# A change to a kernel

A Trainium2 kernel in raw Bass. Each change is traced through the code before it is run; then its result is given, and at the end why.

## The inputs

From the reference program:

~~~python
D_MODEL = 1024
BATCH = 1
SEQ = 2048
DEPTH = 1
CHUNK = 64
EXPAND = 2
D_MIX = EXPAND * D_MODEL
D_ATTN = D_MIX // 2
D_RET = D_MIX - D_ATTN
ATT_HEAD_DIM = 64
ATT_HEADS = D_ATTN // ATT_HEAD_DIM
ATT_KV_HEADS = 4
ATT_GROUP = ATT_HEADS // ATT_KV_HEADS
WINDOW = 128
WINDOW_CHUNKS = WINDOW // CHUNK
RET_HEADS = 8
RET_V_DIM = D_RET // RET_HEADS
RET_QK_DIM = RET_V_DIM // 2
EPS = 1e-6
SPLIT_SIZES = (
    D_ATTN,
    ATT_KV_HEADS * ATT_HEAD_DIM,
    ATT_KV_HEADS * ATT_HEAD_DIM,
    D_ATTN,
    RET_HEADS * RET_QK_DIM,
    RET_HEADS * RET_QK_DIM,
    D_RET,
    D_RET,
)
D_IN_PROJ = sum(SPLIT_SIZES)
SPLIT_POINTS = tuple(sum(SPLIT_SIZES[:i + 1]) for i in range(len(SPLIT_SIZES) - 1))
kernel_name = "hybrid_swa_retention_block"
_drawn_inputs = setup_inputs
def setup_inputs(seed: int = 0) -> dict:
    key = jax.random.key(seed)
    ks = jax.random.split(key, 8)
    f32 = jnp.float32
    x = jax.random.normal(ks[0], (BATCH, SEQ, D_MODEL), f32)
    norm_gain = 1.0 + 0.02 * jax.random.normal(ks[1], (D_MODEL,), f32)
    w_in = jax.random.normal(ks[2], (D_MODEL, D_IN_PROJ), f32) * D_MODEL ** -0.5
    q_norm_gain = 1.0 + 0.02 * jax.random.normal(ks[3], (ATT_HEAD_DIM,), f32)
    k_norm_gain = 1.0 + 0.02 * jax.random.normal(ks[4], (ATT_HEAD_DIM,), f32)
    sink_logits = 0.5 * jax.random.normal(ks[5], (ATT_HEADS,), f32)
    ret_norm_gain = 1.0 + 0.02 * jax.random.normal(ks[6], (D_RET,), f32)
    w_out = jax.random.normal(ks[7], (D_MIX, D_MODEL), f32) * D_MIX ** -0.5
    return {"x": x, "norm_gain": norm_gain, "w_in": w_in, "q_norm_gain": q_norm_gain,
            "k_norm_gain": k_norm_gain, "sink_logits": sink_logits,
            "ret_norm_gain": ret_norm_gain, "w_out": w_out}
def setup_inputs(seed=0):
    import zlib
    import numpy as np
    out = dict(_drawn_inputs(seed))
    spreads = {}
    factors = {'norm_gain': 3.077,
     'q_norm_gain': 8.0,
     'k_norm_gain': 8.0,
     'sink_logits': 8.0,
     'ret_norm_gain': 7.063}
    for name, (base, spread) in spreads.items():
        noise = np.random.default_rng([zlib.crc32(name.encode()), seed]).standard_normal(out[name].shape)
        drawn = base * np.exp(spread * noise) if base else spread * noise
        out[name] = __import__('jax').numpy.asarray(drawn.astype(out[name].dtype))
    for name, factor in factors.items():
        out[name] = (out[name] * factor).astype(out[name].dtype)
    return out
~~~

## The kernel

This version passes the check below. Parts that the changes do not touch are left out, as marked.

~~~python
from contextlib import ExitStack
import concourse.bass as bass
from concourse import mybir
F32 = mybir.dt.float32
F32R = mybir.dt.float32r
ALU = mybir.AluOpType
ACT = mybir.ActivationFunctionType
AX = mybir.AxisListType
P = 128
SEQ, DM = 2048, 1024
CHUNK = 64
HD = 64
HEADS, KVH = 16, 4
RET_HEADS, RV = 8, 128
EPS = 1e-6
BLK = 512
NB = SEQ // BLK
NT = BLK // P
KT = DM // P
NU = KVH
C_AQ, C_AK, C_AV, C_AG, C_RQ, C_RK, C_RV, C_RG = 0, 1024, 1280, 1536, 2560, 3072, 3584, 4608
D_ATTN = 1024
J_QKV, J_AG, J_RQ, J_RK, J_RVG, J_OUT, JOBS = 0, 4, 6, 7, 8, 12, 20
W_SUBS = 8
W_PANELS = 4
W_WIDTH = [384, 512, 512, 512]
W_DMAS = [3, 3, 2, 1]
STEPS = {
    3: [("TQ", 0)], 4: [("TQ", 1)], 5: [("TQ", 2), ("S", 0)], 6: [("TQ", 3), ("S", 1)],
    7: [("PT", 0), ("S", 2)], 8: [("PT", 1), ("PV", 0), ("S", 3)],
    9: [("PT", 2), ("PV", 1), ("A", 0)],
    10: [("PT", 3), ("PV", 2), ("I", 0), ("A", 1)],
    11: [("PV", 3), ("I", 1), ("A", 2)],
    12: [("MT", 0), ("I", 2), ("A", 3)],
    13: [("MT", 1)], 14: [("I", 3)], 15: [("MT", 2)], 17: [("MT", 3)],
}
X_STEPS = {14: 0, 15: 1, 18: 2, 20: 3}
STAGES = 4
CREDIT_JOB, CREDIT_ACC, CREDIT_SAVE, CREDIT_UPD, CREDIT_WL, CREDIT_STORE = JOBS, 2 * NT, 1, NT, 32, 64
def nth(n, per_unit, j):
    return n * per_unit + (j + 1)
def build(nc, x, norm_gain, w_in, q_gain, k_gain, sinks, ret_gain, w_out, c_bias0, c_bias, c_ret, c_ident, out):
    w_in_v = w_in.rearrange("(k p) n -> p k n", p=P)
    w_out_v = w_out.rearrange("(k p) n -> p k n", p=P)
    sinks_v = sinks.rearrange("(h a) -> a h", a=2)
    with ExitStack() as ctx:
        def sb(name, shape, dt=F32):
            return ctx.enter_context(nc.sbuf_tensor(name, shape, dt))
        def pb(name):
            return ctx.enter_context(nc.psum_tensor(name, [P, 512], F32))
        def sem(name):
            return ctx.enter_context(nc.semaphore(name))
# ... lines 53 to 57 left out
        mxH, mxL = sb("mxH", [P, 4, BLK], F32R), sb("mxL", [P, 4, BLK], F32R)
        gate = sb("gate", [P, 2 * BLK])
        sx = sb("sx", [P, 2 * BLK])
        th = sb("th", [P, BLK])
# ... lines 62 to 74 left out
        mixr = sb("mixr", [P, 2, P])
# ... lines 76 to 78 left out
        ss, ms, rstd = sb("ss", [P, 5]), sb("ms", [P, 5]), sb("rstd", [P, 5])
        mhalf = sb("mhalf", [P, 8])
        rqH, rqL = sb("rqH", [P, 2, BLK], F32R), sb("rqL", [P, 2, BLK], F32R)
        rkH, rkL = sb("rkH", [P, BLK], F32R), sb("rkL", [P, BLK], F32R)
        kr = sb("kr", [P, BLK])
        rv = sb("rv", [P, 2, 2, 2, RV], F32R)
        gg = sb("gg", [P, 2, 2 * RV])
        kwr, kwH, kwL = sb("kwr", [P, P]), sb("kwH", [P, P], F32R), sb("kwL", [P, P], F32R)
        amr, aH, aL = sb("amr", [P, 2 * P]), sb("aH", [P, 2 * P], F32R), sb("aL", [P, 2 * P], F32R)
        rst = sb("rst", [P, NU, RV])
        rcur, rHL = sb("rcur", [P, RV]), sb("rHL", [P, 2, RV], F32R)
        oraw, mr = sb("oraw", [P, 2, RV]), sb("mr", [P, 2, RV])
        st, mv, ve, grs = sb("st", [P, 2, 6]), sb("mv", [P, 2, 2]), sb("ve", [P, 2]), sb("grs", [P, 2])
        cret = sb("cret", [P, 513])
        cD, cwq, cwk, cg = cret[:, 0:256], cret[:, 256:384], cret[:, 384:512], cret[:, 512:513]
        gain = sb("gain", [P, 2 * RV])
# ... lines 95 to 98 left out
        jb = [pb("jb0"), pb("jb1")]
        tr, ptb, ob, ab = pb("tr"), pb("ptb"), pb("ob"), pb("ab")
        s2 = ctx.enter_context(nc.psum_tensor("s2", [P, 1024], F32))
        sbk, ro = s2[:, 0:512], s2[:, 512:1024]
        s_parts = s2[:, :].rearrange("p (c r h k) -> p c r h k", c=2, r=2, h=2)
        names = """s_ident s_gains s_mhalf s_zero s_x0 s_x1 s_xsq s_xms s_xr s_xn s_xT s_xH s_xL s_accin s_store
            s_w0 s_w1 s_w2 s_w3 s_wh s_wl s_job s_cattn s_cret s_raw s_sq s_voh s_ms s_rstd s_qn s_tq s_tqh s_tql
            s_s s_x s_nm s_exp s_pn s_pt s_pth s_ptl s_pv s_obc s_mixr s_mixh s_mixl s_agt s_gate
            s_qpr s_rqh s_rql s_rkh s_rkl s_rvt s_rvg s_kw s_kwh s_kwl s_a s_am s_ah s_al
            s_i s_rupd s_oh s_oc s_rh s_rl s_rcur s_var s_grs s_mr s_mt s_mth s_mtl s_acc s_nsink s_carin s_carry
            s_dve""".split()
        S = {name: sem(name) for name in names}
        s_x = [S["s_x0"], S["s_x1"]]
        s_w = [S["s_w0"], S["s_w1"], S["s_w2"], S["s_w3"]]
        ro_parts = ro[:, :].rearrange("p (a h e) -> p a h e", a=2, h=2)
        xbanks = ((ptb, ob), (sbk, ab))
        block = ctx.enter_context(nc.Block())
        @block.sync
        def _(sp):
            def panel(n, u, p):
                for c in range(4):
                    sp.wait_ge(S["s_wl"], nth(n, 32, 8 * (p - 1) + 2 * c + 1) + CREDIT_WL)
                    dst, done = stage[:, c], s_w[c]
                    if p < 3:
                        strips = (((0, 256, C_AQ), (256, 64, C_AK), (320, 64, C_AV)),
                                  ((0, 256, C_AG), (256, 128, C_RQ), (384, 128, C_RK)),
                                  ((0, 256, C_RV), (256, 256, C_RG)))[p]
                        for at, w, col in strips:
                            sp.dma_start(dst[:, :, at:at + w],
                                         w_in_v[:, 2 * c:2 * c + 2, bass.ds(u * w + col, w)]).then_inc(done, 16)
                    else:
                        base = (c % 2) * KT
                        sp.dma_start(dst[:, :, :], w_out_v[:, bass.ds(u * 2 + base, 2),
                                                           (c // 2) * 512:(c // 2 + 1) * 512]).then_inc(done, 16)
            def x_tile(b, t, first=False):
                if t >= 2:
                    sp.wait_ge(S["s_xT"], nth(b, 4, t - 2))
                elif not first:
                    sp.wait_ge(S[("s_tq", "s_pt")[t]], b * NU * NT)
                sp.dma_start(xbuf[t % 2], x[0, bass.ds(b * BLK + t * P, P), :]).then_inc(s_x[t % 2], 16)
            def rest(b, u, first=False, x_next=False):
                n = b * NU + u
                sp.wait_ge(S["s_carry"], n + 1)
                sp.dma_start(bias[:, 0:256], c_bias0[b, u]).then_inc(S["s_cattn"], 16)
                sp.dma_start(bias[:, 256:512], c_bias[u]).then_inc(S["s_cattn"], 16)
                for a in range(2):
                    sp.dma_start(sink[a * 64:a * 64 + 64, :],
                                 sinks_v[a, bass.ds(u * 2, 2)].partition_broadcast(64),
                                 allow_slow_non_contiguous=True).then_inc(S["s_cattn"], 16)
                sp.wait_ge(S["s_var"], 4 * n + CREDIT_UPD)
                sp.dma_start(cret[:, :], c_ret[u]).then_inc(S["s_cret"], 16)
                sp.dma_start(gain[:, :], ret_gain[bass.ds(u * 256, 256)].partition_broadcast(P)).then_inc(S["s_cret"], 16)
                panel(n, u, 1)
                if first:
                    sp.wait_ge(S["s_store"], 64 * b + 64)
                    sp.dma_start(acc[:, :, :], x[0, bass.ds(b * BLK, BLK), :].rearrange("(t p) d -> p t d", p=P)
                                 ).then_inc(S["s_accin"], 16)
# ... lines 156 to 159 left out
            def store(b):
                for t in range(NT):
                    sp.wait_ge(S["s_acc"], b * 32 + (24 + 2 * (t + 1) + CREDIT_ACC))
                    sp.dma_start(out[0, bass.ds(b * BLK + t * P, P), :], acc[:, t]).then_inc(S["s_store"], 16)
            def units(b, x_next):
                rest(b, 0, first=True)
                panel(b * NU + 1, 1, 0)
                with sp.Fori(1, NU - 1) as u:
                    rest(b, u)
                    panel(b * NU + u + 1, u + 1, 0)
                rest(b, NU - 1, x_next=x_next)
# ... lines 171 to 183 left out
            store(NB - 1)
            sp.wait_ge(S["s_store"], 64 * (NB + 1))
        @block.gpsimd
        def _(pool):
            pool.memset(mhalf[:, :], -0.5).then_inc(S["s_mhalf"], 1)
            pool.sem_inc(S["s_wl"], CREDIT_WL)
            pool.wait_ge(S["s_mhalf"], 1)
            def wl(n, p, subs):
                for s in subs:
                    pool.wait_ge(S["s_wh"], nth(n, 32, 8 * p + s))
                    w = W_WIDTH[p]
                    pool.tensor_tensor(wL[p % 2][:, s, 0:w], stage[:, s // 2, s % 2, 0:w],
                                       wH[p % 2][:, s, 0:w].bitcast(F32), ALU.subtract).then_inc(S["s_wl"], 1)
            def rpow(n, t):
                pool.wait_ge(S["s_ms"], nth(n, 4, t))
                pool.tensor_tensor(rstd[:, :], ms[:, :], mhalf[:, 0:5], ALU.pow).then_inc(S["s_rstd"], 1)
            def gpow(n, t):
                pool.wait_ge(S["s_var"], nth(n, 4, t) + CREDIT_UPD)
                pool.tensor_tensor(grs[:, :], ve[:, :], mhalf[:, 0:2], ALU.pow).then_inc(S["s_grs"], 1)
            def xpow(b, t):
                pool.wait_ge(S["s_xms"], nth(b, 4, t))
                pool.tensor_tensor(xr[:, :], xms[:, :], mhalf[:, 0:1], ALU.pow).then_inc(S["s_xr"], 1)
            def unit(b, u, nxt, x_next):
                n = b * NU + u
                rpow(n, 0); wl(n, 1, (0, 1, 2))
                rpow(n, 1); wl(n, 1, (3, 4, 5))
                rpow(n, 2); wl(n, 1, (6, 7))
                rpow(n, 3); wl(n, 2, range(8))
                wl(n, 3, range(0, 6))
                gpow(n, 0); wl(n, 3, (6, 7))
                x = lambda t: xpow(b + 1, t) if x_next else None
                w = lambda *subs: wl(n + 1, 0, subs) if nxt else None
                gpow(n, 1); x(0)
                gpow(n, 2); x(1); w(0, 1)
                gpow(n, 3); w(2, 3); w(4, 5); x(2); w(6, 7); x(3)
            for t in range(NT):
                xpow(0, t)
                wl(0, 0, (2 * t, 2 * t + 1))
            with pool.Fori(0, NB - 1) as b:
                with pool.Fori(0, NU - 1) as u:
                    unit(b, u, True, False)
                unit(b, NU - 1, True, True)
            with pool.Fori(0, NU - 1) as u:
                unit(NB - 1, u, True, False)
            unit(NB - 1, NU - 1, False, False)
        @block.scalar
        def _(act):
# ... lines 231 to 233 left out
            for half in range(2):
                rows = slice(half * HD, half * HD + HD)
                act.dma_start(qkg[rows, 0:1], q_gain.rearrange("(d o) -> d o", o=1)).then_inc(S["s_gains"], 16)
                act.dma_start(qkg[rows, 1:2], k_gain.rearrange("(d o) -> d o", o=1)).then_inc(S["s_gains"], 16)
            def wh(n, p, subs):
                for s in subs:
                    c = s // 2
                    if s == subs[0]:
                        last = {0: J_OUT - 1 - JOBS, 1: JOBS - 1 - JOBS, 2: J_AG - 1, 3: J_RK}[p]
                        act.wait_ge(S["s_job"], nth(n, JOBS, last) + CREDIT_JOB)
                    if s % 2 == 0 or s == subs[0]:
                        done = sum(W_DMAS[:p + 1])
                        act.wait_ge(s_w[c], n * (16 * sum(W_DMAS)) + 16 * done)
                    w = W_WIDTH[p]
                    act.activation(wH[p % 2][:, s, 0:w], stage[:, c, s % 2, 0:w], ACT.Copy).then_inc(S["s_wh"], 1)
            def qkv(n, t):
                act.wait_ge(S["s_job"], nth(n, JOBS, J_QKV + t) + CREDIT_JOB)
                if t >= 2:
                    act.wait_ge(S["s_qn"], nth(n, 4, t - 2))
                act.activation(raw[:, t % 2], jb[t % 2][:, 0:384], ACT.Copy).then_inc(S["s_raw"], 1)
                act.wait_ge(S["s_raw"], nth(n, 4, t))
                if t >= 1:
                    act.wait_ge(S["s_ms"], nth(n, 4, t - 1))
                act.activation(th[:, 0:320], raw[:, t % 2, 0:320], ACT.Square).then_inc(S["s_sq"], 1)
                act.activation(vodd[:, t, 0], raw[:, t % 2, 320:384], ACT.Copy).then_inc(S["s_voh"], 1)
# ... lines 259 to 266 left out
            def ag(n, i):
                act.wait_ge(S["s_job"], nth(n, JOBS, J_AG + i) + CREDIT_JOB)
                if i == 0:
                    act.wait_ge(S["s_ms"], nth(n, 4, 3))
                else:
                    act.wait_ge(S["s_gate"], nth(n, 2, 0))
                act.activation(th[:, :], jb[i % 2][:, :], ACT.Tanh, scale=0.5).then_inc(S["s_agt"], 1)
            def exps(n, t):
                act.wait_ge(S["s_nm"], nth(n, 4, t))
                for i in range(4):
                    v = sx[:, (t % 2) * 512 + i * P:(t % 2) * 512 + (i + 1) * P]
                    act.activation(v, v, ACT.Exp, bias=nm4[:, i:i + 1], accum_out=den[:, i:i + 1])
                act.activation(es[:, :], d4[:, :], ACT.Exp).then_inc(S["s_exp"], 1)
            def pth(n, t):
                act.wait_ge(S["s_pt"], nth(n, 4, t))
                if t >= 1:
                    act.wait_ge(S["s_pv"], nth(n, 4, t - 1))
                act.activation(pTH[:, :], ptb[:, :], ACT.Copy).then_inc(S["s_pth"], 1)
            def rqh(n):
                act.wait_ge(S["s_qpr"], nth(n, 1, 0))
                for a in range(2):
                    rows = slice(a * 64, a * 64 + 64)
                    i = act.activation(rqH[rows, a], th[rows, :], ACT.Copy)
                i.then_inc(S["s_rqh"], 1)
            def rk(n):
                act.wait_ge(S["s_job"], nth(n, JOBS, J_RK) + CREDIT_JOB)
                act.activation(kr[:, :], jb[1][:, :], ACT.Copy)
                act.activation(rkH[:, :], jb[1][:, :], ACT.Copy).then_inc(S["s_rkh"], 1)
            def rvg(n, t):
                act.wait_ge(S["s_job"], nth(n, JOBS, J_RVG + t) + CREDIT_JOB)
                if t >= 2:
                    act.wait_ge(S["s_i"], nth(n, 4, t - 2))
                act.activation(rv[:, t % 2, :, 0], jb[t % 2][:, 0:256].rearrange("p (a e) -> p a e", a=2), ACT.Copy)
                if t == 0:
                    act.wait_ge(S["s_rql"], nth(n, 1, 0))
                else:
                    act.wait_ge(S["s_rvg"], nth(n, 4, t - 1))
                act.activation(th[:, 0:256], jb[t % 2][:, 256:512], ACT.Tanh, scale=0.5).then_inc(S["s_rvt"], 1)
            def obcopy(n, t):
                act.wait_ge(S["s_pv"], nth(n, 4, t))
                if t >= 1:
                    act.wait_ge(S["s_mixr"], nth(n, 4, t - 1))
                act.activation(obt[:, :], ob[64:128, :], ACT.Copy).then_inc(S["s_obc"], 1)
            def mixh(n, t):
                act.wait_ge(S["s_mixr"], nth(n, 4, t))
                act.activation(mxH[:, 0:2, t * P:(t + 1) * P], mixr[:, :, :], ACT.Copy).then_inc(S["s_mixh"], 1)
            def kwh_ah(n, t):
                act.wait_ge(S["s_kw"], nth(n, 4, t))
                if t >= 1:
                    act.wait_ge(S["s_i"], nth(n, 4, t - 1))
                act.activation(kwH[:, :], kwr[:, :], ACT.Copy).then_inc(S["s_kwh"], 1)
                act.wait_ge(S["s_am"], nth(n, 4, t))
                act.activation(aH[:, :], amr[:, :], ACT.Copy).then_inc(S["s_ah"], 1)
            def rh(n, t):
                if t == 0:
                    act.wait_ge(S["s_rcur"], nth(n, 1, 0))
                else:
                    act.wait_ge(S["s_rupd"], nth(n, 4, t - 1) + CREDIT_UPD)
                act.activation(rHL[:, 0], rcur[:, :], ACT.Copy).then_inc(S["s_rh"], 1)
            def ocopy(n, t):
                act.wait_ge(S["s_i"], nth(n, 4, t))
                if t >= 1:
                    act.wait_ge(S["s_mr"], nth(n, 4, t - 1))
                act.activation(oraw[:, :, :], ro_parts[:, :, 0], ACT.Copy).then_inc(S["s_oh"], 1)
            def mth(n, t):
                act.wait_ge(S["s_mt"], nth(n, 4, t))
                act.activation(mxH[:, 2:4, t * P:(t + 1) * P], tr[:, 0:256].rearrange("p (h q) -> p h q", h=2),
                               ACT.Copy).then_inc(S["s_mth"], 1)
            def xsq(b, t, first=False):
                act.wait_ge(s_x[t % 2], b * 32 + 16 * (t // 2 + 1))
                if t >= 1:
                    act.wait_ge(S["s_xms"], nth(b, 4, t - 1))
                elif not first:
                    act.wait_ge(S["s_mixr"], b * NU * NT)
                act.activation(gate[:, :], xbuf[t % 2], ACT.Square, accum_out=xss[:, :]).then_inc(S["s_xsq"], 1)
            def xh(b, t):
                act.wait_ge(S["s_xT"], nth(b, 4, t))
                for h in range(2):
                    for k in range(4):
                        i = act.activation(hTH[:, 4 * h + k, t * P:(t + 1) * P], xbanks[t % 2][h][:, k * P:(k + 1) * P],
                                           ACT.Copy, scale=ngain[:, 4 * h + k:4 * h + k + 1])
                    i.then_inc(S["s_xH"], 1)
            def unit(b, u, nxt, x_next):
# ... lines 350 to 355 left out
                tqh(n, 1); qkv(n, 3); wh(n, 2, [0, 1])
                tqh(n, 2); ag(n, 0); wh(n, 2, [2, 3]); exps(n, 0)
                tqh(n, 3); ag(n, 1); wh(n, 2, [4, 5]); exps(n, 1)
                pth(n, 0); rqh(n); wh(n, 2, [6, 7]); exps(n, 2)
                pth(n, 1); rk(n); obcopy(n, 0); mixh(n, 0); wh(n, 3, [0, 1]); exps(n, 3); rh(n, 0)
                pth(n, 2); rvg(n, 0); obcopy(n, 1); mixh(n, 1); kwh_ah(n, 0); wh(n, 3, [2, 3])
                pth(n, 3); rvg(n, 1); rh(n, 1); kwh_ah(n, 1); ocopy(n, 0); obcopy(n, 2); mixh(n, 2); wh(n, 3, [4, 5])
                rvg(n, 2); rh(n, 2); kwh_ah(n, 2); ocopy(n, 1); obcopy(n, 3); mixh(n, 3); wh(n, 3, [6, 7])
                x(xsq, 0)
                mth(n, 0); rvg(n, 3); rh(n, 3); kwh_ah(n, 3); ocopy(n, 2); w(0, 1)
                x(xsq, 1)
                mth(n, 1); ocopy(n, 3); w(2, 3)
                x(xh, 0); mth(n, 2)
                x(xh, 1); w(4, 5); mth(n, 3)
                x(xsq, 2); w(6, 7)
                x(xsq, 3); x(xh, 2)
                x(xh, 3)
            for t in range(NT):
                xsq(0, t, first=True)
                if t == 1:
                    act.wait_ge(S["s_gains"], 80)
# ... lines 377 to 388 left out
        def _(v):
            UNIT_LINKS = 44
            link_at = [0, 0]
            def link(ins):
                ins.then_inc(S["s_dve"], 1)
                link_at[0] += 1
                v.wait_ge(S["s_dve"], link_at[1] + link_at[0])
            def sub(out, a, h):
                return v.tensor_tensor(out, a, h.bitcast(F32), ALU.subtract)
            v.memset(rst[:, :, :], 0.0).then_inc(S["s_zero"], 1)
            v.memset(rqH[:, :, :].bitcast(F32), 0.0).then_inc(S["s_zero"], 1)
            v.memset(rqL[:, :, :].bitcast(F32), 0.0).then_inc(S["s_zero"], 1)
            v.memset(kcar[:, :, :, :].bitcast(F32), 0.0).then_inc(S["s_zero"], 1)
            v.memset(vcar[:, :, :, :].bitcast(F32), 0.0).then_inc(S["s_zero"], 1)
            v.sem_inc(S["s_acc"], CREDIT_ACC)
            v.sem_inc(S["s_carry"], CREDIT_SAVE)
            v.sem_inc(S["s_rupd"], CREDIT_UPD)
            v.sem_inc(S["s_var"], CREDIT_UPD)
# ... lines 407 to 413 left out
                v.tensor_scalar(nsink[:, :], sink[:, :], -1.0, None, ALU.mult).then_inc(S["s_nsink"], 1)
# ... lines 415 to 417 left out
                v.tensor_copy(rcur[:, :], rst[:, bass.ds(u, 1)].rearrange("p o c -> p (o c)")).then_inc(S["s_rcur"], 1)
            def qkv(n, u, t):
                v.wait_ge(S["s_sq"], nth(n, 4, t))
                link(v.tensor_reduce(ss[:, :], th[:, 0:320].rearrange("p (h d) -> p h d", d=HD), AX.X, ALU.add))
                v.tensor_scalar(ms[:, :], ss[:, :], 1.0 / HD, EPS, ALU.mult, ALU.add).then_inc(S["s_ms"], 1)
                v.wait_ge(S["s_voh"], nth(n, 4, t))
                link(sub(vodd[:, t, 1], raw[:, t % 2, 320:384], vodd[:, t, 0]))
                v.tensor_copy(veven[64:128, t], vodd[0:64, t].bitcast(F32))
                if t < NT - 1:
                    v.tensor_copy(veven[0:64, t + 1], vodd[64:128, t].bitcast(F32))
                else:
                    v.tensor_copy(vcar[0:64, bass.ds(u, 1)].rearrange("p o h c -> p (o h) c"), vodd[64:128, t].bitcast(F32))
                if t >= 2:
                    v.wait_ge(S["s_tq"], nth(n, 4, t - 2))
                v.wait_ge(S["s_rstd"], nth(n, 4, t))
                v.tensor_tensor(qn[:, t % 2, 0:320].rearrange("p (h d) -> p h d", d=HD),
                                raw[:, t % 2, 0:320].rearrange("p (h d) -> p h d", d=HD),
                                rstd[:, :].unsqueeze(2).broadcast_to([P, 5, HD]), ALU.mult)
                v.tensor_tensor(qn[:, t % 2, 320:384], raw[:, t % 2, 256:320],
                                rstd[:, 4:5].broadcast_to([P, HD]), ALU.mult).then_inc(S["s_qn"], 1)
            def tql(n, t):
                v.wait_ge(S["s_tqh"], nth(n, 4, t))
                for a in range(2):
                    rows, other = slice(a * 64, a * 64 + 64), slice(64 - a * 64, 128 - a * 64)
                    v.scalar_tensor_tensor(out=qS[other, t, :, a * 64:a * 64 + 64],
                                           in0=tr[rows, 0:256].rearrange("p (c q) -> p c q", q=64),
                                           scalar=qkg[rows, 0:1], in1=qS[rows, t, :, a * 64:a * 64 + 64].bitcast(F32),
                                           op0=ALU.mult, op1=ALU.subtract)
                cols = slice(CHUNK + t * P, CHUNK + (t + 1) * P)
                v.scalar_tensor_tensor(out=kHL[:, 1, cols], in0=tr[:, 256:384], scalar=qkg[:, 1:2],
                                       in1=kHL[:, 0, cols].bitcast(F32), op0=ALU.mult, op1=ALU.subtract
                                       ).then_inc(S["s_tql"], 1)
            def part1(n, t):
                v.wait_ge(S["s_s"], nth(n, 4, t))
                if t == 0:
                    v.wait_ge(S["s_nsink"], nth(n, 1, 0))
                if t >= 2:
                    v.wait_ge(S["s_pt"], nth(n, 4, t - 2))
                xs = sx[:, (t % 2) * 512:(t % 2 + 1) * 512]
                four = lambda a: a.rearrange("p (c r k) -> p c r k", c=2, r=2)
                bt = four(bias[:, :]) if t == 0 else bias[:, 256:512].rearrange("p (r k) -> p r k", r=2
                                                                                ).unsqueeze(1).broadcast_to([P, 2, 2, P])
                link(v.scalar_tensor_tensor(out=four(xs), in0=s_parts[:, :, :, 0], scalar=HD ** -0.5, in1=bt,
                                            op0=ALU.mult, op1=ALU.add))
                v.scalar_tensor_tensor(out=four(xs), in0=s_parts[:, :, :, 1], scalar=HD ** -0.5, in1=four(xs),
                                       op0=ALU.mult, op1=ALU.add).then_inc(S["s_x"], 1)
                v.wait_ge(S["s_x"], nth(n, 4, t))
                link(v.tensor_reduce(m4[:, :], xs.rearrange("p (r k) -> p r k", k=P), AX.X, ALU.max))
                b2 = lambda a: a[:, :].unsqueeze(1).broadcast_to([P, 2, 2])
                q4 = lambda a: a[:, :].rearrange("p (c h) -> p c h", c=2)
                link(v.scalar_tensor_tensor(out=q4(nm4), in0=q4(m4), scalar=-1.0, in1=b2(nsink), op0=ALU.mult,
                                            op1=ALU.min))
                v.tensor_tensor(q4(d4), q4(nm4), b2(sink), ALU.add).then_inc(S["s_nm"], 1)
            def part2(n, t):
                v.wait_ge(S["s_exp"], nth(n, 4, t))
                link(v.tensor_tensor(den[:, :], den[:, :], es[:, :], ALU.add))
                link(v.reciprocal(rc[:, :], den[:, :]))
                xs = sx[:, (t % 2) * 512:(t % 2 + 1) * 512].rearrange("p (r k) -> p r k", k=P)
                v.scalar_tensor_tensor(out=xs, in0=xs, scalar=0.5, in1=rc[:, :].unsqueeze(2).broadcast_to([P, 4, P]),
                                       op0=ALU.mult, op1=ALU.mult).then_inc(S["s_pn"], 1)
            def agg(n, i):
                v.wait_ge(S["s_agt"], nth(n, 2, i))
                v.scalar_tensor_tensor(out=gate[:, i * 512:(i + 1) * 512], in0=th[:, :], scalar=1.0, in1=jb[i % 2][:, :],
                                       op0=ALU.add, op1=ALU.mult).then_inc(S["s_gate"], 1)
            def ptl(n, t):
                v.wait_ge(S["s_pth"], nth(n, 4, t))
                sub(pTL[:, :], ptb[:, :], pTH[:, :]).then_inc(S["s_ptl"], 1)
            def mix(n, t):
                v.wait_ge(S["s_obc"], nth(n, 4, t))
                link(v.tensor_tensor(obt[:, :], obt[:, :], ob[0:64, :], ALU.add))
                if t == 0:
                    v.wait_ge(S["s_gate"], nth(n, 2, 1))
                else:
                    v.wait_ge(S["s_mixl"], nth(n, 4, t - 1))
                for a in range(2):
                    rows = slice(a * 64, a * 64 + 64)
                    i = v.tensor_tensor(mixr[rows, :, :],
                                        obt[:, :].rearrange("p (h a q) -> p h a q", h=2, a=2)[:, :, a],
                                        gate[rows, :].rearrange("p (h s) -> p h s", h=2)[:, :, t * P:(t + 1) * P],
                                        ALU.mult)
                i.then_inc(S["s_mixr"], 1)
            def mixl(n, t):
                v.wait_ge(S["s_mixh"], nth(n, 4, t))
                sub(mxL[:, 0:2, t * P:(t + 1) * P], mixr[:, :, :], mxH[:, 0:2, t * P:(t + 1) * P]
                    ).then_inc(S["s_mixl"], 1)
            def rq_decay(n):
                v.wait_ge(S["s_job"], nth(n, JOBS, J_RQ) + CREDIT_JOB)
                v.wait_ge(S["s_cret"], 32 * n + 32)
                v.tensor_tensor(th[:, :].rearrange("p (t i) -> p t i", i=P),
                                jb[0][:, :].rearrange("p (t i) -> p t i", i=P),
                                cwq.unsqueeze(1).broadcast_to([P, NT, P]), ALU.mult).then_inc(S["s_qpr"], 1)
            def rql(n):
                v.wait_ge(S["s_rqh"], nth(n, 1, 0))
                for a in range(2):
                    rows = slice(a * 64, a * 64 + 64)
                    i = sub(rqL[rows, a], th[rows, :], rqH[rows, a])
                i.then_inc(S["s_rql"], 1)
            def rkl(n):
                v.wait_ge(S["s_rkh"], nth(n, 1, 0))
                sub(rkL[:, :], jb[1][:, :], rkH[:, :]).then_inc(S["s_rkl"], 1)
            def rvg(n, t):
                v.wait_ge(S["s_rvt"], nth(n, 4, t))
                bank, g = jb[t % 2], gg[:, t % 2]
                sub(rv[:, t % 2, :, 1], bank[:, 0:256].rearrange("p (a e) -> p a e", a=2), rv[:, t % 2, :, 0])
                if t >= 2:
                    v.wait_ge(S["s_mr"], nth(n, 4, t - 2))
                v.scalar_tensor_tensor(out=g, in0=th[:, 0:256], scalar=1.0, in1=bank[:, 256:512], op0=ALU.add,
                                       op1=ALU.mult).then_inc(S["s_rvg"], 1)
            def kw_am(n, t):
                v.wait_ge(S["s_a"], nth(n, 4, t))
                if t >= 1:
                    v.wait_ge(S["s_kwl"], nth(n, 4, t - 1))
                    v.wait_ge(S["s_al"], nth(n, 4, t - 1))
                v.tensor_tensor(kwr[:, :], ab[:, 256:384], cwk, ALU.mult).then_inc(S["s_kw"], 1)
                v.tensor_tensor(amr[:, :], ab[:, 0:256], cD, ALU.mult).then_inc(S["s_am"], 1)
            def kwl_al(n, t):
                v.wait_ge(S["s_kwh"], nth(n, 4, t))
                sub(kwL[:, :], kwr[:, :], kwH[:, :]).then_inc(S["s_kwl"], 1)
                v.wait_ge(S["s_ah"], nth(n, 4, t))
                sub(aL[:, :], amr[:, :], aH[:, :]).then_inc(S["s_al"], 1)
            def rl(n, t):
                v.wait_ge(S["s_rh"], nth(n, 4, t))
                sub(rHL[:, 1], rcur[:, :], rHL[:, 0]).then_inc(S["s_rl"], 1)
            def rupd(n, t, u=None):
                v.wait_ge(S["s_i"], nth(n, 4, t))
                for a in range(2):
                    rows = slice(a * 64, a * 64 + 64)
                    new = rcur[rows, :] if t < NT - 1 else rst[rows, bass.ds(u, 1)].rearrange("p o c -> p (o c)")
                    i = v.scalar_tensor_tensor(out=new, in0=rcur[rows, :], scalar=cg[rows, :],
                                               in1=sbk[rows, a * P:(a + 1) * P], op0=ALU.mult, op1=ALU.add)
                i.then_inc(S["s_rupd"], 1)
            def gna(n, t):
                v.wait_ge(S["s_oh"], nth(n, 4, t))
                v.tensor_tensor(oraw[:, :, :], oraw[:, :, :], ro_parts[:, :, 1], ALU.add).then_inc(S["s_oc"], 1)
                v.wait_ge(S["s_oc"], nth(n, 4, t))
                for h in range(2):
                    i = v.bn_stats(st[:, h], oraw[:, h])
                link(i)
                v.scalar_tensor_tensor(out=gg[:, t % 2], in0=gg[:, t % 2], scalar=0.5, in1=gain[:, :], op0=ALU.mult,
                                       op1=ALU.mult)
                for h in range(2):
                    i = v.bn_aggr(mv[:, h], st[:, h])
                link(i)
                v.tensor_scalar(ve[:, :], mv[:, :, 1], EPS, None, ALU.add).then_inc(S["s_var"], 1)
            def gnb(n, t):
                v.wait_ge(S["s_grs"], nth(n, 4, t))
                for h in range(2):
                    i = v.tensor_scalar(oraw[:, h], oraw[:, h], mv[:, h, 0:1], grs[:, h:h + 1], ALU.subtract, ALU.mult)
                link(i)
                if t >= 1:
                    v.wait_ge(S["s_mt"], nth(n, 4, t - 1))
                v.tensor_tensor(mr[:, :, :], oraw[:, :, :], gg[:, t % 2].rearrange("p (h e) -> p h e", h=2), ALU.mult
                                ).then_inc(S["s_mr"], 1)
            def mtl(n, t):
                v.wait_ge(S["s_mth"], nth(n, 4, t))
                sub(mxL[:, 2:4, t * P:(t + 1) * P], tr[:, 0:256].rearrange("p (h q) -> p h q", h=2),
                    mxH[:, 2:4, t * P:(t + 1) * P]).then_inc(S["s_mtl"], 1)
            def add(n, b, i):
                v.wait_ge(S["s_job"], nth(n, JOBS, J_OUT + i) + CREDIT_JOB)
                if i == 0:
                    v.wait_ge(S["s_accin"], 16 * b + 16)
                v.wait_ge(S["s_acc"], n * 8 + (i + 1))
                a = acc[:, i // 2, (i % 2) * 512:(i % 2 + 1) * 512]
                v.tensor_tensor(a, a, jb[i % 2][:, :], ALU.add).then_inc(S["s_acc"], 1)
            def xms_(b, t):
                v.wait_ge(S["s_xsq"], nth(b, 4, t))
                v.tensor_scalar(xms[:, :], xss[:, :], 1.0 / DM, EPS, ALU.mult, ALU.add).then_inc(S["s_xms"], 1)
            def xn(b, t):
                v.wait_ge(S["s_xr"], nth(b, 4, t))
                v.tensor_scalar(xbuf[t % 2], xbuf[t % 2], xr[:, 0:1], None, ALU.mult).then_inc(S["s_xn"], 1)
            def xl(b, t):
                for h in range(2):
                    v.wait_ge(S["s_xH"], nth(b, 8, 2 * t + h))
# ... lines 591 to 596 left out
            def unit(b, u, x_next):
# ... lines 598 to 601 left out
                qkv(n, u, 0)
                qkv(n, u, 1)
                tql(n, 0); qkv(n, u, 2)
                tql(n, 1); qkv(n, u, 3)
                tql(n, 2); part1(n, 0); agg(n, 0); part2(n, 0)
                tql(n, 3); part1(n, 1); agg(n, 1); part2(n, 1)
                ptl(n, 0); rq_decay(n); part1(n, 2); rql(n); part2(n, 2)
                ptl(n, 1); part1(n, 3); rkl(n); mix(n, 0); mixl(n, 0); part2(n, 3); rl(n, 0)
                ptl(n, 2); rvg(n, 0); mix(n, 1); kw_am(n, 0); mixl(n, 1); kwl_al(n, 0)
                ptl(n, 3); rvg(n, 1); rupd(n, 0); kw_am(n, 1); mix(n, 2); rl(n, 1); kwl_al(n, 1); gna(n, 0)
                mixl(n, 2); gnb(n, 0)
                rvg(n, 2); rupd(n, 1); kw_am(n, 2); mix(n, 3); rl(n, 2); kwl_al(n, 2); gna(n, 1); mixl(n, 3)
                gnb(n, 1); mtl(n, 0)
                rvg(n, 3); rupd(n, 2); kw_am(n, 3); rl(n, 3); kwl_al(n, 3); x(xms_, 0); gna(n, 2)
                v.tensor_copy(kcar[:, bass.ds(u, 1)].rearrange("p o h c -> p (o h) c"),
                              kHL[:, :, BLK:BLK + CHUNK].bitcast(F32)).then_inc(S["s_carry"], 1)
                add(n, b, 0); mtl(n, 1); gnb(n, 2); x(xn, 0); x(xms_, 1)
                add(n, b, 1); rupd(n, 3, u); gna(n, 3); x(xn, 1)
                add(n, b, 2); mtl(n, 2); gnb(n, 3); x(xl, 0)
                add(n, b, 3); x(xl, 1)
                add(n, b, 4); mtl(n, 3); x(xms_, 2)
                add(n, b, 5); x(xn, 2); x(xms_, 3)
                add(n, b, 6); x(xn, 3); x(xl, 2)
                add(n, b, 7); x(xl, 3)
                assert link_at[0] == UNIT_LINKS, link_at
            for t in range(NT):
                xms_(0, t)
                xn(0, t)
                if t >= 1:
# ... lines 631 to 640 left out
        def _(pe):
            pe.sem_inc(S["s_job"], CREDIT_JOB)
            pe.wait_ge(S["s_ident"], 16)
            def mm3(o, pairs):
                last = len(pairs) - 1
                for i, ((lh, ll), (rh_, rl_)) in enumerate(pairs):
                    pe.matmul(o, lh, rh_, start=i == 0, stop=False)
                    pe.matmul(o, lh, rl_, start=False, stop=False)
                    m = pe.matmul(o, ll, rh_, start=False, stop=i == last)
                return m
            def bank_free(n, j):
                if j < 2:
                    pe.wait_ge(S["s_acc"], n * 8 + (6 + j + 1))
                elif j < 6:
                    pe.wait_ge(S["s_raw"], nth(n, 4, j - 2))
# ... lines 656 to 661 left out
                elif j < 14:
                    pe.wait_ge(S["s_rvg"], nth(n, 4, j - 10))
                else:
                    pe.wait_ge(S["s_acc"], nth(n, 8, j - 14) + CREDIT_ACC)
            def job(n, b, j):
# ... lines 667 to 669 left out
                if j < J_OUT:
                    p = 0 if j < J_AG else 1 if j < J_RVG else 2
                    W, L = wH[p % 2], wL[p % 2]
# ... lines 673 to 713 left out
            def S_(n, t):
                pe.wait_ge(S["s_tql"], nth(n, 4, t))
                if t == 0:
                    pe.wait_ge(S["s_carin"], nth(n, 1, 0))
                else:
                    pe.wait_ge(S["s_x"], nth(n, 4, t - 1))
# ... lines 720 to 723 left out
                m.then_inc(S["s_s"], 1)
            def PT(n, t):
                pe.wait_ge(S["s_pn"], nth(n, 4, t))
                if t >= 1:
# ... lines 728 to 731 left out
                m.then_inc(S["s_pt"], 1)
            def PV(n, t):
                pe.wait_ge(S["s_ptl"], nth(n, 4, t))
                if t >= 1:
# ... lines 736 to 739 left out
                    for i, pT in enumerate((pTH, pTL)):
                        m = pe.matmul(o, v, pT[:, par * 256:(par + 1) * 256].rearrange("p (r q) -> p r q", q=64),
                                      start=i == 0, stop=i == 1)
                m.then_inc(S["s_pv"], 1)
            def A(n, t):
                if t == 0:
                    pe.wait_ge(S["s_rql"], nth(n, 1, 0))
                    pe.wait_ge(S["s_rkl"], nth(n, 1, 0))
                else:
                    pe.wait_ge(S["s_am"], nth(n, 4, t - 1))
                cols = slice(t * P, (t + 1) * P)
                pe.transpose(ab[:, 256:384], kr[:, cols], ident[:, :])
                m = mm3(ab[:, 0:256].rearrange("p (a i) -> p a i", a=2),
                        [((rkH[:, cols], rkL[:, cols]), (rqH[:, :, cols], rqL[:, :, cols]))])
                m.then_inc(S["s_a"], 1)
            def I(n, t):
                pe.wait_ge(S["s_rl"], nth(n, 4, t))
                pe.wait_ge(S["s_kwl"], nth(n, 4, t))
                pe.wait_ge(S["s_al"], nth(n, 4, t))
                pe.wait_ge(S["s_rvg"], nth(n, 4, t))
                if t >= 1:
                    pe.wait_ge(S["s_oc"], nth(n, 4, t - 1))
                cols = slice(t * P, (t + 1) * P)
                for a in range(2):
# ... lines 764 to 769 left out
                m = mm3(sbk[:, 0:256].rearrange("p (a e) -> p a e", a=2),
                        [((kwH[:, :], kwL[:, :]), (rv[:, t % 2, :, 0], rv[:, t % 2, :, 1]))])
                m.then_inc(S["s_i"], 1)
            def MT(n, t):
                pe.wait_ge(S["s_mr"], nth(n, 4, t))
                if t >= 1:
                    pe.wait_ge(S["s_mtl"], nth(n, 4, t - 1))
                for h in range(2):
                    m = pe.transpose(tr[:, h * P:(h + 1) * P], mr[:, h], ident[:, :])
                m.then_inc(S["s_mt"], 1)
            steps = {"TQ": TQ, "S": S_, "PT": PT, "PV": PV, "A": A, "I": I, "MT": MT}
            def XT(b, t):
# ... lines 782 to 806 left out
_OUT_SHAPE = (1, SEQ, DM)
def kernel(**inputs):
# ... lines 809 to 834 left out
        rows = slice(64 * a, 64 * a + 64)
# ... lines 836 to 841 left out
    arrays.update(c_bias0_dram=c_bias0, c_bias_dram=c_bias, c_ret_dram=c_ret, c_ident_dram=np.eye(P, dtype=f32))
    args = [nc.dram_tensor(n, a.shape, F32, kind="ExternalInput").ap() for n, a in arrays.items()]
    out = nc.dram_tensor("out_dram", _OUT_SHAPE, F32, kind="ExternalOutput").ap()
# ... lines 845 to 848 left out
~~~

## The check

Each version is built for the chip and then run in the instruction-level simulator with its race detector on. The run must end, and the outputs must be finite and agree with the reference within bounds. A version can fail by a data race, a semaphore race, a deadlock, NaN or inf, wrong values, a read of memory that it has not written, or a refusal by the build. The simulator fills memory that was never written with NaN and refuses most reads of bytes that still belong to an earlier tile. The race detector takes semaphore waits and drains, with what follows from them, as order. Queue order serves between TensorE's matmuls and transposes, except in the row-tile case below; on another engine it does not order a compute instruction's write after an earlier compute instruction's read, whatever the distance. It also counts as data races, when nothing orders them, two engines on one PSUM bank and 32-partition quadrant, reads included; two matmuls from different row tiles of one tiling mode into one bank and quadrant; and two Pool instructions in which different Q7 cores both read or both write the same 16 partitions, the cores being counted from each operand's start partition. A wait on an engine's compute instruction covers its earlier compute instructions. Most reads of SBUF or PSUM bytes last written under another tensor's name are refused, padding included.

## Change 1, to the kernel above

~~~diff
--- before.py
+++ after.py
@@ -29,12 +29,12 @@
     3: [("TQ", 0)], 4: [("TQ", 1)], 5: [("TQ", 2), ("S", 0)], 6: [("TQ", 3), ("S", 1)],
     7: [("PT", 0), ("S", 2)], 8: [("PT", 1), ("PV", 0), ("S", 3)],
     9: [("PT", 2), ("PV", 1), ("A", 0)],
-    10: [("PT", 3), ("PV", 2), ("I", 0), ("A", 1)],
-    11: [("PV", 3), ("I", 1), ("A", 2)],
-    12: [("MT", 0), ("I", 2), ("A", 3)],
-    13: [("MT", 1)], 14: [("I", 3)], 15: [("MT", 2)], 17: [("MT", 3)],
+    10: [("I", 0), ("A", 1), ("PV", 2)],
+    11: [("PT", 3), ("I", 1), ("A", 2)],
+    12: [("PV", 3), ("MT", 0), ("A", 3)],
+    13: [("I", 2)], 14: [("MT", 1)], 15: [("I", 3)], 16: [("MT", 2)], 18: [("MT", 3)],
 }
-X_STEPS = {14: 0, 15: 1, 18: 2, 20: 3}
+X_STEPS = {15: 0, 16: 1, 19: 2, 20: 3}
 STAGES = 4
 CREDIT_JOB, CREDIT_ACC, CREDIT_SAVE, CREDIT_UPD, CREDIT_WL, CREDIT_STORE = JOBS, 2 * NT, 1, NT, 32, 64
 def nth(n, per_unit, j):
@@ -82,7 +82,7 @@
         rkH, rkL = sb("rkH", [P, BLK], F32R), sb("rkL", [P, BLK], F32R)
         kr = sb("kr", [P, BLK])
         rv = sb("rv", [P, 2, 2, 2, RV], F32R)
-        gg = sb("gg", [P, 2, 2 * RV])
+        gg = sb("gg", [P, 3, 2 * RV])
         kwr, kwH, kwL = sb("kwr", [P, P]), sb("kwH", [P, P], F32R), sb("kwL", [P, P], F32R)
         amr, aH, aL = sb("amr", [P, 2 * P]), sb("aH", [P, 2 * P], F32R), sb("aL", [P, 2 * P], F32R)
         rst = sb("rst", [P, NU, RV])
@@ -105,7 +105,7 @@
             s_w0 s_w1 s_w2 s_w3 s_wh s_wl s_job s_cattn s_cret s_raw s_sq s_voh s_ms s_rstd s_qn s_tq s_tqh s_tql
             s_s s_x s_nm s_exp s_pn s_pt s_pth s_ptl s_pv s_obc s_mixr s_mixh s_mixl s_agt s_gate
             s_qpr s_rqh s_rql s_rkh s_rkl s_rvt s_rvg s_kw s_kwh s_kwl s_a s_am s_ah s_al
-            s_i s_rupd s_oh s_oc s_rh s_rl s_rcur s_var s_grs s_mr s_mt s_mth s_mtl s_acc s_nsink s_carin s_carry
+            s_i s_rupd s_oh s_oc s_ggm s_rh s_rl s_rcur s_var s_grs s_mr s_mt s_mth s_mtl s_acc s_nsink s_carin s_carry
             s_dve""".split()
         S = {name: sem(name) for name in names}
         s_x = [S["s_x0"], S["s_x1"]]
@@ -146,6 +146,7 @@
                                  sinks_v[a, bass.ds(u * 2, 2)].partition_broadcast(64),
                                  allow_slow_non_contiguous=True).then_inc(S["s_cattn"], 16)
                 sp.wait_ge(S["s_var"], 4 * n + CREDIT_UPD)
+                sp.wait_ge(S["s_ggm"], 4 * n + CREDIT_UPD)
                 sp.dma_start(cret[:, :], c_ret[u]).then_inc(S["s_cret"], 16)
                 sp.dma_start(gain[:, :], ret_gain[bass.ds(u * 256, 256)].partition_broadcast(P)).then_inc(S["s_cret"], 16)
                 panel(n, u, 1)
@@ -187,6 +188,7 @@
         def _(pool):
             pool.memset(mhalf[:, :], -0.5).then_inc(S["s_mhalf"], 1)
             pool.sem_inc(S["s_wl"], CREDIT_WL)
+            pool.sem_inc(S["s_ggm"], CREDIT_UPD)
             pool.wait_ge(S["s_mhalf"], 1)
             def wl(n, p, subs):
                 for s in subs:
@@ -197,6 +199,24 @@
             def rpow(n, t):
                 pool.wait_ge(S["s_ms"], nth(n, 4, t))
                 pool.tensor_tensor(rstd[:, :], ms[:, :], mhalf[:, 0:5], ALU.pow).then_inc(S["s_rstd"], 1)
+            def rql(n):
+                pool.wait_ge(S["s_wl"], nth(n, 32, 21) + CREDIT_WL)
+                pool.wait_ge(S["s_rqh"], nth(n, 1, 0))
+                for a in range(2):
+                    rows = slice(a * 64, a * 64 + 64)
+                    pool.tensor_tensor(rqL[rows, a], th[rows, :], rqH[rows, a].bitcast(F32), ALU.subtract
+                                       ).then_inc(S["s_rql"], 1)
+                    pool.wait_ge(S["s_rql"], nth(n, 2, a))
+            def mixl(n, t):
+                pool.wait_ge(S["s_mixh"], nth(n, 4, t))
+                cols = slice(t * P, (t + 1) * P)
+                pool.tensor_tensor(mxL[:, 0:2, cols], mixr[:, :, :], mxH[:, 0:2, cols].bitcast(F32), ALU.subtract
+                                   ).then_inc(S["s_mixl"], 1)
+            def ggm(n, t):
+                pool.wait_ge(S["s_rvg"], nth(n, 4, t))
+                if t == 0:
+                    pool.wait_ge(S["s_cret"], 32 * n + 32)
+                pool.tensor_tensor(gg[:, t % 3], gg[:, t % 3], gain[:, :], ALU.mult).then_inc(S["s_ggm"], 1)
             def gpow(n, t):
                 pool.wait_ge(S["s_var"], nth(n, 4, t) + CREDIT_UPD)
                 pool.tensor_tensor(grs[:, :], ve[:, :], mhalf[:, 0:2], ALU.pow).then_inc(S["s_grs"], 1)
@@ -208,9 +228,10 @@
                 rpow(n, 0); wl(n, 1, (0, 1, 2))
                 rpow(n, 1); wl(n, 1, (3, 4, 5))
                 rpow(n, 2); wl(n, 1, (6, 7))
-                rpow(n, 3); wl(n, 2, range(8))
-                wl(n, 3, range(0, 6))
-                gpow(n, 0); wl(n, 3, (6, 7))
+                rpow(n, 3); wl(n, 2, range(6)); rql(n)
+                wl(n, 2, (6, 7)); mixl(n, 0); wl(n, 3, (0, 1)); ggm(n, 0); mixl(n, 1)
+                wl(n, 3, (2, 3)); ggm(n, 1); gpow(n, 0); wl(n, 3, (4, 5)); mixl(n, 2); ggm(n, 2)
+                wl(n, 3, (6, 7)); ggm(n, 3); mixl(n, 3)
                 x = lambda t: xpow(b + 1, t) if x_next else None
                 w = lambda *subs: wl(n + 1, 0, subs) if nxt else None
                 gpow(n, 1); x(0)
@@ -298,7 +319,7 @@
                     act.wait_ge(S["s_i"], nth(n, 4, t - 2))
                 act.activation(rv[:, t % 2, :, 0], jb[t % 2][:, 0:256].rearrange("p (a e) -> p a e", a=2), ACT.Copy)
                 if t == 0:
-                    act.wait_ge(S["s_rql"], nth(n, 1, 0))
+                    act.wait_ge(S["s_rql"], nth(n, 2, 1))
                 else:
                     act.wait_ge(S["s_rvg"], nth(n, 4, t - 1))
                 act.activation(th[:, 0:256], jb[t % 2][:, 256:512], ACT.Tanh, scale=0.5).then_inc(S["s_rvt"], 1)
@@ -359,15 +380,13 @@
                 pth(n, 0); rqh(n); wh(n, 2, [6, 7]); exps(n, 2)
                 pth(n, 1); rk(n); obcopy(n, 0); mixh(n, 0); wh(n, 3, [0, 1]); exps(n, 3); rh(n, 0)
                 pth(n, 2); rvg(n, 0); obcopy(n, 1); mixh(n, 1); kwh_ah(n, 0); wh(n, 3, [2, 3])
-                pth(n, 3); rvg(n, 1); rh(n, 1); kwh_ah(n, 1); ocopy(n, 0); obcopy(n, 2); mixh(n, 2); wh(n, 3, [4, 5])
-                rvg(n, 2); rh(n, 2); kwh_ah(n, 2); ocopy(n, 1); obcopy(n, 3); mixh(n, 3); wh(n, 3, [6, 7])
-                x(xsq, 0)
-                mth(n, 0); rvg(n, 3); rh(n, 3); kwh_ah(n, 3); ocopy(n, 2); w(0, 1)
-                x(xsq, 1)
-                mth(n, 1); ocopy(n, 3); w(2, 3)
-                x(xh, 0); mth(n, 2)
-                x(xh, 1); w(4, 5); mth(n, 3)
-                x(xsq, 2); w(6, 7)
+                rvg(n, 1); rh(n, 1); kwh_ah(n, 1); obcopy(n, 2); ocopy(n, 0); mixh(n, 2); wh(n, 3, [4, 5])
+                pth(n, 3); rvg(n, 2); rh(n, 2); kwh_ah(n, 2); ocopy(n, 1); wh(n, 3, [6, 7])
+                obcopy(n, 3); mth(n, 0); rvg(n, 3); mixh(n, 3)
+                x(xsq, 0); rh(n, 3); kwh_ah(n, 3); ocopy(n, 2); x(xsq, 1)
+                mth(n, 1); w(0, 1)
+                ocopy(n, 3); w(2, 3); x(xh, 0); mth(n, 2)
+                x(xh, 1); w(4, 5); x(xsq, 2); w(6, 7); mth(n, 3)
                 x(xsq, 3); x(xh, 2)
                 x(xh, 3)
             for t in range(NT):
@@ -496,31 +515,21 @@
                                         gate[rows, :].rearrange("p (h s) -> p h s", h=2)[:, :, t * P:(t + 1) * P],
                                         ALU.mult)
                 i.then_inc(S["s_mixr"], 1)
-            def mixl(n, t):
-                v.wait_ge(S["s_mixh"], nth(n, 4, t))
-                sub(mxL[:, 0:2, t * P:(t + 1) * P], mixr[:, :, :], mxH[:, 0:2, t * P:(t + 1) * P]
-                    ).then_inc(S["s_mixl"], 1)
             def rq_decay(n):
                 v.wait_ge(S["s_job"], nth(n, JOBS, J_RQ) + CREDIT_JOB)
                 v.wait_ge(S["s_cret"], 32 * n + 32)
                 v.tensor_tensor(th[:, :].rearrange("p (t i) -> p t i", i=P),
                                 jb[0][:, :].rearrange("p (t i) -> p t i", i=P),
                                 cwq.unsqueeze(1).broadcast_to([P, NT, P]), ALU.mult).then_inc(S["s_qpr"], 1)
-            def rql(n):
-                v.wait_ge(S["s_rqh"], nth(n, 1, 0))
-                for a in range(2):
-                    rows = slice(a * 64, a * 64 + 64)
-                    i = sub(rqL[rows, a], th[rows, :], rqH[rows, a])
-                i.then_inc(S["s_rql"], 1)
             def rkl(n):
                 v.wait_ge(S["s_rkh"], nth(n, 1, 0))
                 sub(rkL[:, :], jb[1][:, :], rkH[:, :]).then_inc(S["s_rkl"], 1)
             def rvg(n, t):
                 v.wait_ge(S["s_rvt"], nth(n, 4, t))
-                bank, g = jb[t % 2], gg[:, t % 2]
+                bank, g = jb[t % 2], gg[:, t % 3]
                 sub(rv[:, t % 2, :, 1], bank[:, 0:256].rearrange("p (a e) -> p a e", a=2), rv[:, t % 2, :, 0])
-                if t >= 2:
-                    v.wait_ge(S["s_mr"], nth(n, 4, t - 2))
+                if t >= 3:
+                    v.wait_ge(S["s_mr"], nth(n, 4, t - 3))
                 v.scalar_tensor_tensor(out=g, in0=th[:, 0:256], scalar=1.0, in1=bank[:, 256:512], op0=ALU.add,
                                        op1=ALU.mult).then_inc(S["s_rvg"], 1)
             def kw_am(n, t):
@@ -553,20 +562,20 @@
                 for h in range(2):
                     i = v.bn_stats(st[:, h], oraw[:, h])
                 link(i)
-                v.scalar_tensor_tensor(out=gg[:, t % 2], in0=gg[:, t % 2], scalar=0.5, in1=gain[:, :], op0=ALU.mult,
-                                       op1=ALU.mult)
+            def gnv(n, t):
                 for h in range(2):
                     i = v.bn_aggr(mv[:, h], st[:, h])
                 link(i)
-                v.tensor_scalar(ve[:, :], mv[:, :, 1], EPS, None, ALU.add).then_inc(S["s_var"], 1)
+                v.tensor_scalar(ve[:, :], mv[:, :, 1], 4.0, 4.0 * EPS, ALU.mult, ALU.add).then_inc(S["s_var"], 1)
             def gnb(n, t):
                 v.wait_ge(S["s_grs"], nth(n, 4, t))
+                v.wait_ge(S["s_ggm"], nth(n, 4, t) + CREDIT_UPD)
                 for h in range(2):
                     i = v.tensor_scalar(oraw[:, h], oraw[:, h], mv[:, h, 0:1], grs[:, h:h + 1], ALU.subtract, ALU.mult)
                 link(i)
                 if t >= 1:
                     v.wait_ge(S["s_mt"], nth(n, 4, t - 1))
-                v.tensor_tensor(mr[:, :, :], oraw[:, :, :], gg[:, t % 2].rearrange("p (h e) -> p h e", h=2), ALU.mult
+                v.tensor_tensor(mr[:, :, :], oraw[:, :, :], gg[:, t % 3].rearrange("p (h e) -> p h e", h=2), ALU.mult
                                 ).then_inc(S["s_mr"], 1)
             def mtl(n, t):
                 v.wait_ge(S["s_mth"], nth(n, 4, t))
@@ -605,22 +614,20 @@
                 tql(n, 1); qkv(n, u, 3)
                 tql(n, 2); part1(n, 0); agg(n, 0); part2(n, 0)
                 tql(n, 3); part1(n, 1); agg(n, 1); part2(n, 1)
-                ptl(n, 0); rq_decay(n); part1(n, 2); rql(n); part2(n, 2)
-                ptl(n, 1); part1(n, 3); rkl(n); mix(n, 0); mixl(n, 0); part2(n, 3); rl(n, 0)
-                ptl(n, 2); rvg(n, 0); mix(n, 1); kw_am(n, 0); mixl(n, 1); kwl_al(n, 0)
-                ptl(n, 3); rvg(n, 1); rupd(n, 0); kw_am(n, 1); mix(n, 2); rl(n, 1); kwl_al(n, 1); gna(n, 0)
-                mixl(n, 2); gnb(n, 0)
-                rvg(n, 2); rupd(n, 1); kw_am(n, 2); mix(n, 3); rl(n, 2); kwl_al(n, 2); gna(n, 1); mixl(n, 3)
-                gnb(n, 1); mtl(n, 0)
-                rvg(n, 3); rupd(n, 2); kw_am(n, 3); rl(n, 3); kwl_al(n, 3); x(xms_, 0); gna(n, 2)
+                ptl(n, 0); rq_decay(n); part1(n, 2); part2(n, 2)
+                ptl(n, 1); part1(n, 3); rkl(n); mix(n, 0); part2(n, 3); rl(n, 0)
+                ptl(n, 2); rvg(n, 0); mix(n, 1); kw_am(n, 0); kwl_al(n, 0)
+                rvg(n, 1); rupd(n, 0); kw_am(n, 1); rl(n, 1); kwl_al(n, 1); mix(n, 2); gna(n, 0)
+                ptl(n, 3); gnv(n, 0); rvg(n, 2); rupd(n, 1); kw_am(n, 2); gnb(n, 0); rl(n, 2); kwl_al(n, 2); gna(n, 1)
+                rvg(n, 3); gnv(n, 1); mix(n, 3); kw_am(n, 3); gnb(n, 1); mtl(n, 0)
                 v.tensor_copy(kcar[:, bass.ds(u, 1)].rearrange("p o h c -> p (o h) c"),
                               kHL[:, :, BLK:BLK + CHUNK].bitcast(F32)).then_inc(S["s_carry"], 1)
-                add(n, b, 0); mtl(n, 1); gnb(n, 2); x(xn, 0); x(xms_, 1)
-                add(n, b, 1); rupd(n, 3, u); gna(n, 3); x(xn, 1)
-                add(n, b, 2); mtl(n, 2); gnb(n, 3); x(xl, 0)
-                add(n, b, 3); x(xl, 1)
-                add(n, b, 4); mtl(n, 3); x(xms_, 2)
-                add(n, b, 5); x(xn, 2); x(xms_, 3)
+                rupd(n, 2); add(n, b, 0); rl(n, 3); kwl_al(n, 3); x(xms_, 0); gna(n, 2)
+                add(n, b, 1); gnv(n, 2); x(xn, 0); x(xms_, 1); mtl(n, 1)
+                add(n, b, 2); gnb(n, 2); rupd(n, 3, u); gna(n, 3); x(xn, 1)
+                add(n, b, 3); gnv(n, 3); mtl(n, 2); x(xl, 0)
+                add(n, b, 4); gnb(n, 3); x(xms_, 2); x(xl, 1)
+                add(n, b, 5); x(xn, 2); mtl(n, 3); x(xms_, 3)
                 add(n, b, 6); x(xn, 3); x(xl, 2)
                 add(n, b, 7); x(xl, 3)
                 assert link_at[0] == UNIT_LINKS, link_at
@@ -743,7 +750,7 @@
                 m.then_inc(S["s_pv"], 1)
             def A(n, t):
                 if t == 0:
-                    pe.wait_ge(S["s_rql"], nth(n, 1, 0))
+                    pe.wait_ge(S["s_rql"], nth(n, 2, 1))
                     pe.wait_ge(S["s_rkl"], nth(n, 1, 0))
                 else:
                     pe.wait_ge(S["s_am"], nth(n, 4, t - 1))
~~~

### Trace

1. Hunks in order.
   - `STEPS` and `X_STEPS` move PT3, PV2/3, I2/3, MT1-3 and XT0-2.
   - `gg` goes from 2 to 3 slots, adding 1 KiB per partition.
   - `s_ggm` is new, with a credit of 4 from Pool and a wait in SP's `rest`.
   - Pool gains `rql`, `mixl` and `ggm`, and its unit order is rewritten.
   - `s_rql` now counts two per unit, with ACT's `rvg` and PE's `A` adjusted.
   - ACT's unit order is rewritten.
   - DVE loses `rql`, `mixl` and the gain multiply. `gna` is split into `gna` and `gnv`, `ve` is scaled by 4, `gnb` waits on `s_ggm`, and the unit order is rewritten.

2. Counts. `wl(n, 2, range(6))` brings `s_wl` to 32+32n+22, and `nth(n, 32, 21) + CREDIT_WL` is that same number. `s_rql` reads 2n+1 after a=0 and 2n+2 after a=1; `rvg` and `A` wait for `nth(n, 2, 1)` = 2n+2. `s_ggm` starts at 4, so `gnb(0,0)` waits for 5 and `gnb(n,3)` for 4n+8; SP waits for 4n+4, meaning all four of unit n-1. The links in `gna` drop from two to one and `gnv` has one, so 44 stands.

3. Arithmetic. The 0.5 left `gg`. Now `ve = 4*var + 4*EPS`, and its power -0.5 is half of the old reciprocal root. The product in `mr` is unchanged.

4. Pool cores in `rql`. For a=1 the operands start at partition 64, so the cores counted from there differ from those that serve partitions 64-127 in `wl`. The Trainium skill says consecutive Pool instructions are no barrier between Q7 cores. Before a=0 Pool waits on its own `s_wl`; after each half it waits `nth(n, 2, a)`. So a=1 starts with earlier work complete, and `wl(n, 2, (6, 7))` starts after a=1 completes. No overlap remains.

5. `th` and `rqL`. Does ACT's tanh overwrite `th` under Pool's read? `rvg` at t=0 waits for both halves, and `s_rql` follows `s_rqh`, so ACT's own read is covered too. `rqL` of the previous unit is read by A3 and I3; `s_rqh(n)` follows `s_qpr(n)`, which follows DVE's adds on jobs queued after both. The initial memset of `rqL` precedes `s_qpr` on DVE.

6. `mixr`. Pool's `mixl(n,t)` reads it and `mix(n,t+1)` waits `s_mixl`. At t=0 of the next unit `mix` waits only `s_gate`; is `mixl(n-1,3)` done? DVE's `qkv(n,u,0)` waited `s_rstd`, incremented by Pool's `rpow(n,0)`, queued after `mixl(n-1,3)`. A wait on it covers that read.

7. `gg`. Slot 0 takes t=0 and t=3. `rvg(n,3)` waits `s_mr` of t=0, and `gnb(n,0)` waited `s_ggm` of t=0. `ggm` waits `s_rvg`. For the next unit, `rvg(n+1,0)` follows `s_rvt`, behind ACT's `mth(n,3)`, behind MT3, which waits `s_mr(n,3)`. The `gain` and `cret` reload waits for both `s_ggm` and `s_var`; rupd3, which reads `cg`, now comes before `gnv(n,3)`, so it is covered.

8. `mv`, `st`, `ve`, `grs`, `oraw`. DVE runs gna0, gnv0, gnb0, gna1, gnv1, gnb1, gna2, gnv2, gnb2, gna3, gnv3, gnb3. Each `gnv` rewrites `mv` after the link inside the previous `gnb`. `bn_stats` of t+1 follows the link in `gnv(t)`. `ve` is rewritten after DVE waited `s_grs`. `gpow(t+1)` writes `grs` after `s_var(t+1)`, past `gnb(t)`'s link. `ocopy(t+1)` waits `s_mr(t)`. In `gnv` the read of `mv` follows `link(i)`.

9. Deadlock, first half. The body of the step loop is left out; MT(t) now sits at 12+2t, the relation MT0 already had to job 12. The jobs are taken to run after their step.
   - j9: A0 needs Pool's `rql`, which needs `rqh`, ahead of `wh(n, 2, [6, 7])`.
   - j10: I0 needs rl0, kwl0, al0, rvg0, all by DVE's `ptl(n, 2)` line; PV2 needs ptl2.
   - DVE's next line needs ACT's rvg1, rh1, kwh_ah1, obcopy2, ocopy0, in ACT's order; mix2 needs Pool's mixl1, behind ggm0, available.
   - j11: PT3 gives pth3 and ptl3. I1 needs oc0 from gna0, issued before ptl3.
   - gnb0 needs gpow0, behind ggm1 (rvg1, done).
   - j12: PV3 needs ptl3; MT0 needs mr0 from gnb0; A3 needs am2, on the same line.

10. Deadlock, the tight place: gnb1 waits for gpow1, which on Pool sits behind ggm3 and mixl3. ggm3 needs DVE's rvg3, and mixl3 needs mixh3 and mix3. DVE runs rvg3, gnv1, mix3, kw_am3, then gnb1. ACT's rvg3 and mixh3 come after obcopy3 and mth0, which need PV3 and MT0 only. So the ring opens.

11. Deadlock, tail. mtl0 lets job 12 run; I2 follows at j13, then rupd2, rh3, kwl_al3, gna2. On ACT xsq0 stands before rh3 and needs mix3, done. job 13 needs rvg3. MT1 needs mr1 from gnb1; mth1 then mtl1; job 14, then add2. I3 needs rl3 and oc2, before add1. gnb2 precedes gna3, whose ocopy3 needs mr2. `w(0, 1)` stands before ocopy3 on ACT; formerly it stood before xsq1, so it already preceded XT1. XT0 needs xn0 after add1. mth2 follows xh0; MT2 is at 16, so mtl2 follows. MT3 at 18 needs mr3 from gnb3 after add4, whose job 16 is earlier. mtl3 follows add5 and precedes add6, whose job 18 needs it. XT2 at 19 needs xn2; XT3 needs xn3 after add6. No circle is found. The exact order of SP's left-out x-tile lines is not shown.

12. PSUM. The waits in XT are left out; if they include `s_xn`, then xn0 follows ptl3 and mix3 (banks `ptb`, `ob`), xn1 follows rupd3 and kw_am3 (`sbk`, `ab`), xn2 follows xl0, and xn3 follows xl1. I(t) writes `sbk` after rl(t), behind rupd(t-1), and `ro` after `s_oc`. PV3 comes after mix2. `tr` passes MT(t), mth, mtl, MT(t+1) by `s_mtl`.

13. Legality. Pool's new operands are all SBUF; the Trainium skill bars Pool from PSUM, and `th`, `mixr`, `gg` and `gain` are not there. The space total cannot be formed; growth is 1 KiB.

14. Weighing: no fault is established. The riskiest new access is Pool's offset-64 half of `rql`, closed by the waits on `s_wl` and `nth(n, 2, a)`; next is `mixr` across units, closed by `s_rstd`. The left-out lines are the remaining doubt. The forecast is a pass.

Verdict before the run: it passes the check (chance of passing: 81 in 100).

### Result

The version passed the check.

## Why change 1 passed

A near version failed with a data race:

~~~text
RaceCondition: Serialization hazard (Pool instruction with Q7 core 4 reading SBUF partitions 64-79 then Pool instruction with Q7 core 0 reading SBUF partitions 64-79): the earlier instruction is Pool instruction #36 and engine Pool is only synchronized with Pool instructions through #30 when the current instruction issues; two Q7 cores both reading, or both writing, the same 16 SBUF partitions at the same time can corrupt data and hang the Pool engine (seen on trn2 hardware). Make the Pool engine wait for the earlier instruction's completion before it issues the current one.
Earlier instruction:
[cut]
~~~

From that version to this one (the hunks that bear on the fault; 6 others are left out):

~~~diff
--- before.py
+++ after.py
@@ -201,9 +201,11 @@
                 pool.tensor_tensor(rstd[:, :], ms[:, :], mhalf[:, 0:5], ALU.pow).then_inc(S["s_rstd"], 1)
             def rql(n):
+                pool.wait_ge(S["s_wl"], nth(n, 32, 21) + CREDIT_WL)
                 pool.wait_ge(S["s_rqh"], nth(n, 1, 0))
                 for a in range(2):
                     rows = slice(a * 64, a * 64 + 64)
-                    i = pool.tensor_tensor(rqL[rows, a], th[rows, :], rqH[rows, a].bitcast(F32), ALU.subtract)
-                i.then_inc(S["s_rql"], 1)
+                    pool.tensor_tensor(rqL[rows, a], th[rows, :], rqH[rows, a].bitcast(F32), ALU.subtract
+                                       ).then_inc(S["s_rql"], 1)
+                    pool.wait_ge(S["s_rql"], nth(n, 2, a))
             def mixl(n, t):
                 pool.wait_ge(S["s_mixh"], nth(n, 4, t))
@@ -318,5 +320,5 @@
                 act.activation(rv[:, t % 2, :, 0], jb[t % 2][:, 0:256].rearrange("p (a e) -> p a e", a=2), ACT.Copy)
                 if t == 0:
-                    act.wait_ge(S["s_rql"], nth(n, 1, 0))
+                    act.wait_ge(S["s_rql"], nth(n, 2, 1))
                 else:
                     act.wait_ge(S["s_rvg"], nth(n, 4, t - 1))
@@ -748,5 +751,5 @@
             def A(n, t):
                 if t == 0:
-                    pe.wait_ge(S["s_rql"], nth(n, 1, 0))
+                    pe.wait_ge(S["s_rql"], nth(n, 2, 1))
                     pe.wait_ge(S["s_rkl"], nth(n, 1, 0))
                 else:
~~~

The easiest place to break is the half split of `rql` on Pool. For `a=1` the operands start at partition 64, so core 0 serves partitions 64-79. The full-width `wl(n, 2, range(6))` just before reads those partitions with core 4, and `wl(n, 2, (6, 7))` does so again afterwards.

The deciding rule, from the message, is that two Q7 cores must not both read, or both write, the same 16 partitions at once. The Trainium skill adds that consecutive Pool instructions are no barrier between cores.

The near version had neither added wait and incremented `s_rql` once, after both halves. Its run reports core 4 then core 0 on 64-79, with Pool synchronized only through #30 when the earlier instruction was #36. The likely pair is a preceding `wl` and the `a=1` half.

Here `pool.wait_ge(S["s_wl"], nth(n, 32, 21) + CREDIT_WL)` needs 32n+54, which only the sixth `wl` of panel 2 completes. `pool.wait_ge(S["s_rql"], nth(n, 2, a))` then holds Pool until each half is done, so the following `wl` cannot overlap. `A` and ACT's `rvg` wait for 2n+2, so both halves of `rqL` exist before use. A version with only one of the two waits was not run.

On a chip. No chip run of this version is shown, and a pass in the simulator leaves that open.

The trace in hindsight. The forecast was right. Step 4 decided it: it named the operand start at partition 64, and closed both the preceding and the following `wl` by the two added waits. Step 10 is false in "which need PV3 and MT0 only": `obcopy(n, 3)` also waits `s_mixr` for `t=2`. That `mix(n, 2)` stands on an earlier DVE line than `mix(n, 3)`, so its conclusion survives. Step 6 has a like slip in "waits only `s_gate`": `mix` waits `s_obc` first at every `t`, which takes nothing from its argument by `s_rstd`. Steps 9, 11 and 12 rested partly on left-out lines: the placing of jobs against `STEPS`, the waits in XT and SP's x-tile lines. The run settles those doubts for the simulator: no deadlock and no bank conflict turned up.

To carry over. When a Pool instruction is moved in with operands that start at a partition other than its neighbours' start, map the cores from that start and look for a Pool wait on completion both before and after it.
